# A change to a kernel

A Trainium2 kernel in Tile. Each change is traced through the code before it is run; then its result is given, and at the end why.

## The inputs

From the reference program:

~~~python
D_MODEL = 1024
BATCH = 1
SEQ = 1024
DEPTH = 1
CHUNK = 64
SUB = 16
N_SUB = CHUNK // SUB
EPS = 1e-6
A_HEADS = 8
A_DK = 128
A_KEY = A_HEADS * A_DK
A_DV = D_MODEL // A_HEADS
B_HEADS = 4
B_KEY = D_MODEL // 2
B_DK = B_KEY // B_HEADS
B_DV = D_MODEL // B_HEADS
B_RANK = 16
B_GATE_NORM = 16.0
C_HEADS = 8
C_DK = 128
C_KEY = C_HEADS * C_DK
C_DV = D_MODEL // C_HEADS
C_CONV = 4
C_QKV = 2 * C_KEY + D_MODEL
D_FF = 4 * D_MODEL
N_BRANCH = 3
SPLITS = (A_KEY, A_KEY, D_MODEL, D_MODEL,
          B_KEY, B_KEY, D_MODEL, B_RANK, D_MODEL,
          C_QKV, C_HEADS, C_HEADS, D_MODEL,
          N_BRANCH * D_MODEL)
N_IN = 2 * A_KEY + 2 * D_MODEL + 2 * B_KEY + 2 * D_MODEL + B_RANK + C_QKV + 2 * C_HEADS + D_MODEL + N_BRANCH * D_MODEL
_first_inputs = first_inputs
_narrow_inputs = first_inputs
D_MIX = D_MODEL
HEAD_DIM = 64
A_WIDTH = 3 * D_MIX // 8
A_HEADS_2 = A_WIDTH // HEAD_DIM
A_BLOCK = 128
B_WIDTH = 3 * D_MIX // 8
B_HEADS_2 = B_WIDTH // HEAD_DIM
def setup_inputs(seed=0):
    out = dict(first_inputs(seed))
    for name, value in second_inputs(seed + 1).items():
        if name != "x":
            out[name + "_2"] = value
    return out
def setup_inputs(seed=0):
    import zlib
    import numpy as np
    out = dict(_drawn_inputs(seed))
    spreads = {}
    factors = {'norm_mix_g_2': 8.0,
     'a_v_norm_g_2': 8.0,
     'a_spatial_w_2': 2.679,
     'a_spatial_b_2': 8.0,
     'b_conv_b_2': 8.0,
     'b_rg_w_2': 8.0,
     'b_rg_b_2': 64.0,
     'b_ig_w_2': 7.202,
     'b_ig_b_2': 64.0,
     'b_lambda_2': 4.785,
     'c_a_re_2': 64.0,
     'c_a_im_2': 39.048,
     'c_log_dt_2': 6.667,
     'c_b_re_2': 58.112,
     'c_b_im_2': 59.992,
     'c_c_re_2': 57.696,
     'c_c_im_2': 60.248,
     'c_glu_w_2': 7.092,
     'c_glu_b_2': 8.0,
     'mix_out_norm_g_2': 8.0,
     'norm_ffn_g_2': 8.0,
     'router_group_w_2': 4.708,
     'router_group_b_2': 8.0,
     'router_expert_w_2': 5.799,
     'router_expert_b_2': 64.0,
     'expert_w_gate_2': 4.708,
     'expert_w_up_2': 4.353,
     'expert_w_down_2': 4.366,
     'final_norm_g_2': 8.364}
    for name, (base, spread) in spreads.items():
        noise = np.random.default_rng([zlib.crc32(name.encode()), seed]).standard_normal(out[name].shape)
        drawn = base * np.exp(spread * noise) if base else spread * noise
        out[name] = jnp.asarray(drawn.astype(out[name].dtype))
    for name, factor in factors.items():
        out[name] = (out[name] * factor).astype(out[name].dtype)
    return out
~~~

## The kernel

This version passes the check below. Parts that the changes do not touch are left out, as marked.

~~~python
import math
from contextlib import ExitStack
import concourse.bass as bass
import concourse.tile as tile
from concourse import mybir
from concourse._compat import with_exitstack
import concourse._compat as _compat
def _quiet(msg, *args, **kwargs):
    pass
_compat.warn_once_per_call_stack = _quiet
_compat.log.warn_once_per_call_stack = _quiet
F32 = mybir.dt.float32
F32R = mybir.dt.float32r
I32 = mybir.dt.int32
U32 = mybir.dt.uint32
AF = mybir.ActivationFunctionType
OP = mybir.AluOpType
AX = mybir.AxisListType
PSUM = bass.MemoryType.PSUM
DRAM = bass.MemoryType.DRAM
POOL = mybir.EngineType.Pool
PE = mybir.EngineType.PE
T = 1024
D = 1024
NT = 8
EPS = 1e-6
PASSES = ((0, 0), (0, 1), (1, 0))
ORDER = [4 * g + j for j in range(4) for g in range(4)]
def bcast_rows(ap, n, parts=128):
    return bass.AP(tensor=ap.tensor, offset=ap.offset, ap=[[0, parts], [1, n]])
class Kern:
    PRI, PRC = 4000, 8000
    AHEAD = 6
# ... lines 34 to 40 stand in the diff
        s.ctx, s.tc, s.nc, s.A, s.out, s.dbg = ctx, tc, tc.nc, A, out, dbg or {}
        s.clk = 0.0
        s.cst = ctx.enter_context(tc.tile_pool(name="cst", bufs=1))
        s.dr = ctx.enter_context(tc.tile_pool(name="dr", bufs=1, space=DRAM))
        s.pp = ctx.enter_context(tc.tile_pool(name="pp", bufs=1, space=PSUM))
    def emit(s, name, ap, view=None):
# ... lines 47 to 63 left out
        return s.pp.tile([128, 512], F32, name="pl", tag="pl", bufs=2)
# ... lines 65 to 68 left out
    def consts(s):
        nc, cst = s.nc, s.cst
        with s.pool("cw") as w:
            fi = w.tile([128, 128], I32, name="fi")
            nc.gpsimd.iota(fi, pattern=[[1, 128]], base=0, channel_multiplier=0)
            pi = w.tile([128, 128], I32, name="pi")
            nc.gpsimd.iota(pi, pattern=[[0, 128]], base=0, channel_multiplier=1)
            xo = w.tile([128, 128], I32, name="xo")
            nc.vector.tensor_tensor(xo, fi, pi, op=OP.bitwise_xor)
            xf = w.tile([128, 128], F32, name="xf")
            nc.vector.tensor_copy(xf, xo)
            df = w.tile([128, 128], I32, name="df")
            nc.gpsimd.iota(df, pattern=[[1, 128]], base=0, channel_multiplier=-1)
# ... lines 82 to 92 left out
            nc.scalar.copy(s.oner, one)
# ... lines 94 to 97 left out
            for h in (1, 2, 4, 8, 16):
# ... lines 99 to 101 left out
                nc.vector.scalar_tensor_tensor(m, xf, float(2 * h), a, op0=OP.is_lt, op1=OP.mult)
# ... lines 103 to 105 left out
    def rsqrt(s, out, in_, scale, eps, n):
        nc = s.nc
        nc.vector.tensor_scalar(out, in_, scale, eps, op0=OP.mult, op1=OP.add)
        nc.gpsimd.tensor_tensor(out, out, s.mhalf[:out.shape[0], :n], op=OP.pow)
    def split(s, dst, src, n):
        s.nc.scalar.copy(dst[:, 0], src)
        s.nc.vector.tensor_sub(dst[:, 1], src, dst[:, 0].bitcast(F32))
    def piece(s, parts, k, at=None):
# ... lines 114 to 119 left out
        if at is None:
            at = s.wp, "wh", 3
        if isinstance(at, tuple):
            wp, tag, bufs = at
            w = wp.tile([128, 2, 512], F32R, name="wh", tag=tag, bufs=bufs)
        else:
            w = at
        rv = raw.rearrange("p (k n) -> p k n", k=k)[:, :, :off]
        wv = w.rearrange("p a (k n) -> p a k n", k=k)[:, :, :, :off]
        with s.tc.high_priority(s.PRI):
            s.nc.scalar.copy(wv[:, 0], rv)
            s.nc.vector.tensor_sub(wv[:, 1], rv, wv[:, 0].bitcast(F32))
        return w.rearrange("p a (k n) -> p a k n", k=k)
    def wcols(s, ap, *ranges, at=(None,) * 4):
        v = ap.rearrange("(k p) n -> p k n", p=128)
        return [s.piece([v[:, 2 * kp:2 * kp + 2, a:a + n] for a, n in ranges], 2, at[kp])
                for kp in range(4)]
    def run(s, gen):
        for _ in gen:
            pass
    def g_dense_ch(s, hT, W, evac, ths=(0, 1), ns=(0, 1)):
        acc = {}
        for kp in range(4):
            for n in ns:
                for th in ths:
# ... lines 145 to 147 left out
                    for k in range(2):
                        for i, (a, b) in enumerate(PASSES):
# ... lines 150 to 157 left out
    def g_dense_tok(s, hT, W, evac, tps=range(4)):
        acc = {}
        for kp in range(4):
            for tp in tps:
# ... lines 162 to 164 left out
                for j in range(2):
                    t = 2 * tp + j
                    for k in range(2):
                        for i, (a, b) in enumerate(PASSES):
# ... lines 169 to 188 left out
    def drive(s, blocks, queues):
        cur, state = None, [None] * len(queues)
        while True:
            best, moved = None, False
            for n, q in enumerate(queues):
                if state[n] is None:
                    if not q:
                        continue
                    state[n] = [q.pop(0), s.clk, None]
                st = state[n]
                if st[2] is not None:
                    if not st[2]():
                        continue
                    st[1:] = [max(st[1], s.clk), None]
                if st[1] > s.clk:
                    best = st[1] if best is None else min(best, st[1])
                    continue
                w = next(st[0], False)
                if w is False:
# ... lines 208 to 212 left out
            if moved:
                continue
            if cur is None:
                for i, (ok, fn) in enumerate(blocks[:s.AHEAD]):
                    if ok is None or ok():
# ... lines 218 to 220 left out
            if cur is not None:
                if next(cur, False) is False:
                    cur = None
            elif best is not None:
# ... lines 225 to 228 left out
    def to_T(s, src, dst, t4):
        nc = s.nc
        for g in range(2):
            pt = s.psl()
            for k in range(4):
                nc.tensor.transpose(pt[:, k * 128:(k + 1) * 128],
                                    src[:, (4 * g + k) * 128:(4 * g + k + 1) * 128], s.ident)
            pv = pt.rearrange("p (k t) -> p k t", k=4)
            hi = dst[:, 0, 4 * g:4 * g + 4, t4 * 128:(t4 + 1) * 128]
            nc.scalar.copy(hi, pv)
            nc.vector.tensor_sub(dst[:, 1, 4 * g:4 * g + 4, t4 * 128:(t4 + 1) * 128], pv,
                                 hi.bitcast(F32))
    def phase0(s, hT):
        nc, A = s.nc, s.A
        g = s.wk.tile([128, D], F32, name="gain0", tag="Gc", bufs=1)
        nc.scalar.dma_start(g, bcast_rows(A["ln_mix_pre"], D))
        x = A["x"][0].rearrange("(t p) d -> t p d", p=128)
        def norm(t):
            xt = (s.wc, s.wk)[t % 2].tile([128, D], F32, name="xt", tag=("wc", "ia")[t % 2], bufs=3)
            nc.sync.dma_start(xt, x[t])
            h = s.wc.tile([128, D], F32, name="h0", tag="ic", bufs=4)
            r = s.wk.tile([128, 1], F32, name="r0", tag="css", bufs=3)
            nc.scalar.activation(h, xt, AF.Square, accum_out=r)
            s.rsqrt(r, r, 1.0 / D, EPS, 1)
# ... lines 253 to 255 left out
        for t in range(NT):
            nxt = norm(t + 1) if t < NT - 1 else None
# ... lines 258 to 283 left out
    def units(s, hT, w_in, yT_d):
# ... lines 285 to 289 left out
        on = s.on
# ... lines 291 to 295 left out
        def gate(key, tag, off_g, off_m, onorm):
# ... lines 297 to 306 left out
        def first():
            free["ic"] -= 2
            free["ia"] -= 3
            P = P0
            W1 = s.wcols(w_in, (O["c_q"], 128), (O["c_k"], 128),
                         at=(V0[:, 0], V0[:, 1], (s.wk, "wa", 2), (s.wk, "wa", 2)))
# ... lines 313 to 329 left out
        for j in range(4):
            for hh in range(2):
                h = 2 * j + hh
                P = dict(h=h, j=j, hh=hh) if h else P0
# ... lines 334 to 378 left out
    def params1(s):
        nc, A, cst = s.nc, s.A, s.c1
        wk = s.wk
        rows = s.wc.tile([108, 128], F32, name="prow", tag="oc", bufs=1)
# ... lines 383 to 407 left out
        s.on = {}
# ... lines 409 to 412 left out
    def small1(s, hT, w_in, QB):
# ... lines 414 to 450 left out
        nc.scalar.activation(u, u, AF.Exp, scale=-1.0)
# ... lines 452 to 476 left out
        s.rows = s.dr.tile([2, 64, 128], F32, name="rows")
# ... lines 478 to 487 left out
    def decay_b(s):
# ... lines 489 to 493 left out
        for h in range(4):
# ... lines 495 to 497 left out
            for th in range(2):
# ... lines 499 to 501 left out
                mn.append(wk.tile([128, 512], F32, name="gmn", tag="tmp2", bufs=2))
# ... lines 503 to 527 left out
    def finish(s, y, po, cs, dv, G, gc, rho, osc, first):
# ... lines 529 to 533 left out
        nc.vector.tensor_reduce(ss[:, :n], sq[:, :n * dv].rearrange("p (c d) -> p c d", c=n),
                                axis=AX.X, op=OP.add)
# ... lines 536 to 552 left out
        if not first:
            yv = y[:, cs[0]:cs[0] + n, gc:gc + dv]
            nc.gpsimd.tensor_add(yv, yv, tmp[:, :n * dv].rearrange("p (c d) -> p c d", c=n))
    def gla(s, qkf, key, j, vc, dv, gc, osc, first, flush):
# ... lines 557 to 643 left out
        V = s.V
        S = None
        n = 512 // dv
        last = key == ("B", 3)
# ... lines 648 to 678 left out
        V = wk.tile([128, 8, 256], F32, name="V", tag="V", bufs=1)
# ... lines 680 to 728 left out
                o = wk.tile([128, 512], F32, name="yo", tag="te", bufs=s.B_TE)
# ... lines 730 to 737 left out
        nc.scalar.activation(acc, R, AF.Copy, scale=s.cw[:, 3, ci:ci + 1])
# ... lines 739 to 758 left out
    def tok_ss(s, src, keep, ss):
        nc, wk = s.nc, s.wk
        for g in range(2):
# ... lines 762 to 768 left out
            nc.vector.tensor_reduce(ss[:, 4 * g:4 * g + 4], sq.rearrange("p (c d) -> p c d", c=4),
                                    axis=AX.X, op=OP.add)
            yield s.W_T + (0.5 if keep is not None else 0.0)
    def prep_c(s, P):
# ... lines 773 to 779 left out
        be = s.wc.tile([128, 8, 128], F32, name="be", tag="be", bufs=1)
        nc.scalar.dma_start(be.rearrange("p c i -> p (c i)"), bcast_rows(s.rows[1, h * 8], T))
        E = s.wc.tile([128, 8, 128], F32, name="E", tag="E", bufs=1)
# ... lines 783 to 823 left out
    def prep_v(s, P):
        nc, wk = s.nc, s.wk
        h, v = P["h"], P["v"]
        P["B"] = B = s.wc.tile([128, 8, 128], F32, name="Bv", tag="wc", bufs=3)
# ... lines 828 to 835 left out
    def base_inverse(s):
# ... lines 837 to 840 left out
        X = s.wc.tile([128, 8, 32], F32, name="Xt", bufs=1)
# ... lines 842 to 853 left out
    def inverse(s, P):
# ... lines 855 to 859 left out
        X = s.wc.tile([128, 8, 128], F32, name="X", tag="br", bufs=1)
# ... lines 861 to 978 left out
        xt = pool.tile([128, D], F32, name="xr", tag="xr", bufs=2)
# ... lines 980 to 991 left out
    def phase2(s, yT_d, x1_d):
        nc, tc, A = s.nc, s.tc, s.A
        w = A["w_out"][0].rearrange("(k p) n -> p k n", p=128)
        yv = yT_d.rearrange("(k p) t -> p k t", p=128)
# ... lines 996 to 1025 left out
    def phase3(s, hT, x1_d, x2_d):
# ... lines 1027 to 1030 left out
        with s.pool("p3", "right") as pl, s.pool("p3a") as pa:
# ... lines 1032 to 1059 left out
            def rows(fb, nh, at=None):
                return [s.piece([dv[:, 2 * fb + k:2 * fb + k + 1, nh * 512:(nh + 1) * 512]], 1, at)
                        for k in range(2)]
            with s.pool("p3w", "right") as pw:
                at = ((pw, "wu", 8),) * 4
                s.dense_halves(hT, [expand(0, at), expand(1, at)])
            acc = pa.tile([128, 8, D], F32, name="acc")
            for fb in range(16 - s.LATE):
                if fb > 1:
                    s.dense_ch(hT, *expand(fb))
                for nh in range(2):
                    P = rows(fb, nh)
# ... lines 1072 to 1079 left out
            with s.pool("p3b") as pb:
                gp = s.gain(pb, "ln_mlp_post")
                gn = s.gain(pb, "norm_mix_g_2")
                P = [[rows(fb, nh, (pb, "wd", 4 * s.LATE - 2) if nh == 0 or fb < 15 else None)
# ... lines 1084 to 1099 left out
    def s5_tables(s, pl):
        nc, A, cst = s.nc, s.A, s.cst
        V = nc.vector
        src = pl.tile([8, 3, 2, 64], F32, name="s5src")
# ... lines 1104 to 1114 left out
        are, aim, dt = k[:, 0], k[:, 1], k[:, 2]
# ... lines 1116 to 1119 left out
        V.tensor_scalar(t, th, 0.15915494309189535, None, op0=OP.mult)
        V.tensor_scalar(t, t, 12582912.0, None, op0=OP.add)
        V.tensor_scalar(t, t, 12582912.0, None, op0=OP.subtract)
# ... lines 1123 to 1126 left out
        nc.scalar.activation(sh, th, AF.Sin, scale=0.5)
        nc.scalar.activation(em, ex, AF.Tanh, scale=0.5)
        nc.scalar.activation(t, ex, AF.Exp)
        V.scalar_tensor_tensor(em, t, 1.0, em, op0=OP.add, op1=OP.mult)
        s.r8 = cst.tile([128, 8], F32, name="r8")
        nc.scalar.activation(s.r8, ex, AF.Exp, scale=8.0)
        V.tensor_mul(c1, sh, sh)
        V.tensor_scalar(c1, c1, -2.0, None, op0=OP.mult)
        P = pl.tile([128, 2, 9, 8], F32, name="s5P")
        re1, im1 = k[:, 14], k[:, 15]
        V.scalar_tensor_tensor(re1, c1, 1.0, em, op0=OP.add, op1=OP.mult)
        V.tensor_add(re1, re1, c1)
        V.scalar_tensor_tensor(im1, em, 1.0, sn, op0=OP.add, op1=OP.mult)
# ... lines 1140 to 1161 left out
        B = pl.tile([128, 4, 8, 16], F32, name="s5B")
# ... lines 1163 to 1206 left out
        for g4 in range(4):
            ps = s.psl()
            for gi in range(4):
                g = g4 * 4 + gi
                gg, q = divmod(g, 8)
# ... lines 1212 to 1248 left out
    def phase4(s, hT, x2_d, x3_d, hn_d, next_pools):
        nc, tc, A = s.nc, s.tc, s.A
        pl = s.p4
# ... lines 1252 to 1257 left out
        def load_cols(name, n, k=1):
            t = pl.tile([128, k, n], F32, name=name.replace("_2", "p"))
            for i in range(k):
                src = A[name][0] if k == 1 else A[name][0][i]
                nc.scalar.dma_start(t[:, i], src.rearrange("(m p) -> p m", p=128))
            return t
        first = [e9("w9", F32R).rearrange("p a b c -> p (a b c)")[:, :2048]
                 .rearrange("p (n a c) -> p n a c", n=2, a=2) for _ in range(3)]
        first = [(f[:, 0], f[:, 1]) for f in first]
# ... lines 1267 to 1344 left out
        for e in range(2):
            src = A["a_spatial_b_2"][0]
# ... lines 1347 to 1411 left out
    def s5_front(s, pl, t4, e, cx):
        nc = s.nc
        V = nc.vector
# ... lines 1415 to 1420 left out
        X = e("s5X").rearrange("p a q n -> p (a q n)")[:, :2048].rearrange("p (g n) -> p g n", g=16)
        src = cxp_d.rearrange("g (q c) s n -> s c (g q) n", c=16)
# ... lines 1423 to 1452 left out
        V.tensor_tensor_scan(U[0], Rf, a, 0.0, op0=OP.mult, op1=OP.add)
        V.tensor_tensor_scan(U[1], Rf, b, 0.0, op0=OP.mult, op1=OP.add)
# ... lines 1455 to 1465 left out
        def back(dcol, glb):
# ... lines 1467 to 1473 left out
            y_d = s.dr.tile([8, 16, 16, 128], F32, name="s5y_d")
            for g4 in range(4):
                ps = s.psl()
                for gi in range(4):
                    g = g4 * 4 + gi
                    gg, q = divmod(g, 8)
                    o = ps[:, gi * 128:(gi + 1) * 128]
                    x = slice(gg * 64, gg * 64 + 64)
# ... lines 1482 to 1486 left out
                yo = pl.tile([128, 4, 128], F32, name="s5yo", tag="q2", bufs=3)
                nc.scalar.copy(yo, ps.rearrange("p (g n) -> p g n", g=4))
                nc.scalar.dma_start(y_d.rearrange("s c g n -> (s c) g n")[:, g4 * 4:g4 * 4 + 4], yo)
# ... lines 1490 to 1492 left out
            for g in range(2):
                yc = t4("s5yc")
                ycv = yc.rearrange("p (s n) -> p s n", s=8)
                for q in range(8):
                    nc.scalar.dma_start(ycv[q * 16:(q + 1) * 16],
                                        y_d.rearrange("s c g n -> g c s n")[g * 8 + q])
# ... lines 1499 to 1502 left out
                yg.append(yc)
            out = []
            for n in range(2):
                y = t4("s5out")
                yv = y.rearrange("p (n s) -> p s n", s=8)
                for th in range(2):
# ... lines 1509 to 1514 left out
                    nc.scalar.activation(tt, ps, AF.Tanh, scale=0.5, bias=glb[:, 0, n:n + 1])
                    V.scalar_tensor_tensor(yv[:, th * 4:(th + 1) * 4],
# ... lines 1517 to 1519 left out
                out.append(y)
            return out
        yield back
    def project(s, t4, e9, yA, yB, yC, x2_d, x3_d, hn_d, next_pools):
        nc, tc, A, pl = s.nc, s.tc, s.A, s.p4
        V = nc.vector
# ... lines 1526 to 1541 left out
        V.tensor_reduce(fold, s.ident.rearrange("p (j c) -> p c j", j=4)[:, :20], axis=AX.X, op=OP.add)
        lg = s.mo.tile([128, 8, 20], F32, name="lg")
        rn = pl.tile([128, 8], F32, name="rn")
        yT = [s.htile("y2T") for _ in range(2)]
        xv = x2_d.rearrange("(t p) d -> t p d", p=128)
        o1 = []
        def normed(Y, k0, scale, mul):
            acc = t4("ysq")
            for i, y in enumerate(Y):
# ... lines 1551 to 1558 left out
            r = pl.tile([128, 8], F32, name="yr", bufs=3)
            s.rsqrt(r, ps[:, :8], scale, EPS, 8)
            if mul != 1.0:
                V.tensor_scalar(r, r, mul, None, op0=OP.mult)
            for k, y in enumerate(Y, k0):
                for th in range(2):
                    x = slice(th * 512, (th + 1) * 512)
                    hi = yT[th][:, 0, k]
                    nc.scalar.activation(hi, y[:, x], AF.Copy, scale=g[:, k:k + 1])
# ... lines 1568 to 1572 left out
        def add(o, ps, r, t):
            with tc.high_priority(s.PRI):
                V.scalar_tensor_tensor(o, ps, r[:, t:t + 1], o, op0=OP.mult, op1=OP.add)
        def partial(ks, r):
            for cb in range(4):
                x = slice(cb * 256, (cb + 1) * 256)
                acc = [s.psd() for _ in range(4)]
                for kk in (ks[:2], ks[2:]):
                    if not kk:
                        continue
                    W = s.piece([w[:, kk[0]:kk[-1] + 1, x]], len(kk))
                    for t in range(8):
                        o = acc[t // 2][:, t % 2 * 256:(t % 2 + 1) * 256]
                        for n, k in enumerate(kk):
                            for i, (a, b) in enumerate(PASSES):
# ... lines 1588 to 1594 left out
        for t in range(8):
            o1.append(t4("o1"))
# ... lines 1597 to 1600 left out
        PA = [e9("pA", F32R).rearrange("p a b c -> p (a b c)")[:, :2048]
              .rearrange("p (n a c) -> p n a c", n=2, a=2) for _ in range(3)]
# ... lines 1603 to 1608 left out
        nc.scalar.dma_start(gn, bcast_rows(A["norm_ffn_g_2"], D))
        s.route_consts()
        H = {}
        def norm(t):
            with tc.high_priority(s.PRI):
                x = o1[t]
                nc.sync.dma_start(x3_d.rearrange("(t p) d -> t p d", p=128)[t], x)
# ... lines 1616 to 1618 left out
                s.rsqrt(rn[:, t:t + 1], ss, 1.0 / D, EPS, 1)
                V.scalar_tensor_tensor(h, x, rn[:, t:t + 1], gn, op0=OP.mult, op1=OP.mult)
                nc.sync.dma_start(hn_d.rearrange("(t p) d -> t p d", p=128)[t], h)
        def turn(t):
            with tc.high_priority(s.PRI):
                x, hT = o1[t], t4("hnT").rearrange("p (k t) -> p k t", k=8)
                for gg in range(2):
                    pt = s.psl()
                    for k in range(4):
                        nc.tensor.transpose(pt[:, k * 128:(k + 1) * 128],
                                            x[:, (4 * gg + k) * 128:(4 * gg + k + 1) * 128], s.ident)
                    nc.scalar.copy(hT[:, 4 * gg:4 * gg + 4], pt.rearrange("p (k t) -> p k t", k=4))
            H[t] = hT
        L = {}
        def logits(t):
            with tc.high_priority(s.PRI):
# ... lines 1635 to 1640 left out
                nc.scalar.copy(L[t], ps[:, :128])
# ... lines 1642 to 1647 left out
        def tl(name, *shape, dt=F32):
            n = math.prod(shape)
            if off[1] is None or off[0] + n > 1024:
# ... lines 1651 to 1655 left out
            if len(shape) > 1:
                k = dict(zip("abc", shape))
# ... lines 1658 to 1660 left out
        with tc.manual_schedule(engines={PE}):
            for t in range(10):
                if t < 8:
                    x = o1[t]
                    for nh in range(2):
                        ps = s.psd()
                        for k in range(3):
                            for i, (a, b) in enumerate(PASSES):
# ... lines 1669 to 1673 left out
                    if t >= 2:
                        logits_sum(t - 2)
                        if t - 2 in (s.ROUTE - 1, s.ROUTE + 1):
                            next(early)
# ... lines 1678 to 1686 left out
    def route_consts(s):
        nc, mo = s.nc, s.mo
        def iota(name, n, pattern, base, mul):
            t = mo.tile([128, n], F32, name=name)
            nc.gpsimd.iota(t, pattern=pattern, base=base, channel_multiplier=mul,
                           allow_small_or_imprecise_dtypes=True)
            return t
        s.iof = iota("iof", 128, [[1, 128]], 0, 0)
        s.tokf = iota("tokf", 16, [[1024, 2], [128, 8]], 1, 1).rearrange("p (i t) -> p i t", i=2)
        s.taken = mo.tile([128, 16], F32, name="taken")
# ... lines 1697 to 1702 stand in the diff
        n = hi - lo
        io = s.iof[:, None, :16]
        i4 = io[:, :, :4].to_broadcast([128, n, 4])
        scr = tl("rscr", n, 4)
        sc1 = tl("rsc1", n)
        def first_max(x, mx, oh):
            V.tensor_reduce(mx, x, axis=AX.X, op=OP.max)
            V.tensor_tensor(scr, x, mx[:, :, None].to_broadcast([128, n, 4]), op=OP.is_lt)
            V.scalar_tensor_tensor(scr, scr, 8.0, i4, op0=OP.mult, op1=OP.add)
            V.tensor_reduce(sc1, scr, axis=AX.X, op=OP.min)
# ... lines 1713 to 1720 left out
        V.tensor_reduce(gw, ge, axis=AX.X, op=OP.add)
# ... lines 1722 to 1727 left out
        V.tensor_reduce(es, pr.rearrange("p t (g e) -> p t e g", g=4), axis=AX.X, op=OP.add)
# ... lines 1729 to 1732 left out
        OH = [tl("OH", n, 16) for _ in range(2)]
        for oh, o in zip(OH, (o1, o2)):
# ... lines 1735 to 1748 left out
        if hi == 8:
            nc.tensor.matmul(ps[:, 128:144], s.ones, C[:, n], start=True, stop=True,
                             skip_group_check=True)
            s.cnt = s.mo.tile([128, 16], I32, name="cnt")
            V.tensor_copy(s.cnt, ps[:, 128:144])
            s.form = s.mo.tile([128, 16], I32, name="form")
# ... lines 1755 to 1763 left out
        dq = tl("dq", 2, n, dt=I32)
        df = tl("destf", 2, n)
        for i in range(2):
            V.tensor_mul(pr, OH[i], rk)
            V.tensor_reduce(df[:, i], pr, axis=AX.X, op=OP.add)
        V.tensor_copy(dq, df)
        di = tl("di", 2, 2 * n, dt=I32)
        dv = di.rearrange("p a (i t) -> p a i t", i=2)
        V.tensor_scalar(dv[:, 0], dq, 127, None, op0=OP.bitwise_and)
# ... lines 1773 to 1790 left out
        if hi == 8:
            s.slots = s.mo.tile([128, 128], I32, name="slots")
            V.tensor_scalar(s.slots, tb, -1.0, None, op0=OP.add)
        p = tl("rp", n)
        V.tensor_sub(p, m2, m1)
        nc.scalar.activation(p, p, AF.Exp)
        V.tensor_scalar(m1, p, 1.0, None, op0=OP.add)
        V.reciprocal(m1, m1)
        V.tensor_mul(s.gate[:, 0, lo:hi], m1, gw)
        V.tensor_mul(s.gate[:, 1, lo:hi], s.gate[:, 0, lo:hi], p)
        V.tensor_reduce(p, M.rearrange("p t (g e) -> p t e g", g=4)[:, :, 3], axis=AX.X, op=OP.add)
# ... lines 1802 to 1813 stand in the diff
        for kind, q, *i in list(s.at)[len(P):n]:
            late = len(P) % sum(s.B_RW) >= s.B_RW[0]
            i = i[0] if i else 0
            k = 4 if kind == "w" and i < 4 else 2
# ... lines 1818 to 1826 stand in the diff
                      for w in ("expert_w_gate_2", "expert_w_up_2")]
            elif kind == "w":
                vs = [rows("expert_w_down_2", ORDER[q])[:, 2 * i - 8:2 * i - 6]]
            n1 = t.shape[-1] // max(len(vs), 1)
            for j, v in enumerate(vs):
                if after is not None:
                    s.nc.vector.tensor_copy(t[:, 0, j * n1:j * n1 + 1], after[:, 0:1])
                s.nc.sync.dma_start(t[..., j * n1:(j + 1) * n1], v)
            P.append(t)
    def part(s, *k):
        return s.parts[s.at[k]]
    def weight(s, q, i):
        if i < 16:
            return s.part("w", q, i // 4)[:, i % 4]
        k, nh = divmod(i - 16, 2)
        return s.part("w", q, 4 + k // 2)[:, k % 2, nh * 512:(nh + 1) * 512]
    def moe(s, hn_d, x3_d, y_d):
# ... lines 1844 to 1857 stand in the diff
                nc.scalar.activation(junk, x, AF.Square, accum_out=rs)
                s.rsqrt(rs, rs, 1.0 / D, EPS, 1)
            def put(x, idx):
                d = nc.gpsimd.indirect_dma_start(
                    out=s.out, out_offset=bass.IndirectOffsetOnAxis(ap=idx, axis=0), in_=x,
                    in_offset=None, bounds_check=T - 1, oob_is_err=False)
# ... lines 1864 to 1879 stand in the diff
                    out=x, out_offset=None, in_=hn_d, in_offset=bass.IndirectOffsetOnAxis(
                        ap=(ifull if full else ia)[:n, o:o + 1], axis=0),
                    **({} if full else dict(bounds_check=T - 1, oob_is_err=False)))
            def gather(e, b, tag, bufs):
                x = pl.tile([128, D], F32, name="xg", tag=tag, bufs=bufs)
                fetch(e, b, x, True)
                return x
            def turn(x, xT):
                for g in range(2):
# ... lines 1889 to 1894 left out
                    nc.scalar.copy(hi, pv)
                    V.tensor_sub(xT[:, 1, 4 * g:4 * g + 4], pv, hi.bitcast(F32))
            def turn_half(x, xT, p):
                pt = s.psl()
                for k in range(8):
                    nc.tensor.transpose(pt[:, k * 64:(k + 1) * 64], x[p:p + 64, k * 128:(k + 1) * 128],
                                        s.ident[p:p + 64, p:p + 64])
                pv = pt.rearrange("p (k t) -> p k t", k=8)
                nc.scalar.copy(xT[:, :, :64], pv)
                V.tensor_sub(xT[:, :, 64:], pv, xT[:, :, :64].bitcast(F32))
            def cut(q, i):
# ... lines 1906 to 1945 stand in the diff
                        h = pl.tile([128, 10, 64], F32R, name="ehH", tag="ehH", bufs=1)
                        nc.scalar.copy(h[:, 4::5], s.ident.rearrange("p (a t) -> p a t", a=2))
                    else:
                        h = pl.tile([128, 2, 4, 128], F32R, name="ehT", tag="ehT", bufs=2)
                    B.append((xT, b, half, h, []))
                def bank(half, w):
                    return s.psd() if alone or not half else (s.pss, s.pst)[w]()
                def piece(i):
                    return ring[i % s.B_PC]
                def done(i):
# ... lines 1956 to 1958 left out
                    elif nxt is not None:
                        cut(nxt, n - 24)
                    for f in steps.get(i, ()):
                        f()
                def gate_up(blk, fh, k):
                    xT, _, half, _, P = blk
                    w = piece(8 * fh + k)
                    if len(P) == fh:
                        P.append(bank(half, fh))
                    if half:
# ... lines 1969 to 1971 left out
                    else:
                        for i, (a, c) in enumerate(PASSES):
                            nc.tensor.matmul(P[fh], xT[:, a, k], w[:, c], start=(k == 0 and i == 0),
                                             stop=(k == 7 and i == 2))
                def unit(blk, fh):
                    _, _, half, hT, P = blk
                    with tc.high_priority(s.PRI):
                        g, u = P[fh][:, :256], P[fh][:, 256:]
                        if half:
                            t = pl.tile([128, 512], F32, name="th", tag="yoh", bufs=1)
                            nc.scalar.copy(t[:, :256], g)
                            V.tensor_copy(t[:, 256:], u)
                        else:
                            t = pl.tile([128, 256], F32, name="et", tag="et", bufs=3)
                            nc.scalar.activation(t, g, AF.Tanh, scale=0.5)
                            V.scalar_tensor_tensor(t, t, 1.0, g, op0=OP.add, op1=OP.mult)
                            V.scalar_tensor_tensor(t, t, 0.5, u, op0=OP.mult, op1=OP.mult)
                    def turned():
# ... lines 1990 to 1994 left out
                        if half:
# ... lines 1996 to 2000 left out
                            nc.scalar.activation(y, g, AF.Tanh, scale=0.5)
# ... lines 2002 to 2004 left out
                        hi, lo = [hT[:, 5 * fh + i:5 * fh + i + 3:2] if half else hT[:, i, 2 * fh:2 * fh + 2]
                                  for i in range(2)]
                        nc.scalar.copy(hi, pv)
# ... lines 2008 to 2012 left out
                for blk in B:
                    for k in range(s.LEAD):
                        gate_up(blk, 0, k)
                        if blk is B[-1]:
                            done(k)
                turns = []
                for i in range(s.LEAD, 16):
                    if i == 8:
                        turns = [unit(blk, 0) for blk in B[::-1]]
                    for blk in B:
# ... lines 2023 to 2026 left out
                turns = [unit(blk, 1) for blk in B[::-1]]
                tail()
                Q = [[] for _ in B]
                def down(j, k, nh):
                    _, _, half, hT, _ = B[j]
                    if len(Q[j]) == nh:
                        Q[j].append(bank(half, nh))
                    w = piece(16 + 2 * k + nh)
                    for i, (a, c) in enumerate(PASSES):
                        r = 2 * k + k // 2 + a
                        h = hT[:, r:r + 2].rearrange("p a t -> p (a t)") if half else hT[:, a, k]
                        nc.tensor.matmul(Q[j][nh], h, w[:, c], start=(k == 0 and i == 0),
                                         stop=(k == 3 and i == 2))
                for n, (k, nh) in enumerate(((0, 0), (1, 0), (0, 1), (1, 1), (2, 0), (2, 1), (3, 0), (3, 1))):
                    for j in range(len(B)):
                        down(j, k, nh)
# ... lines 2043 to 2072 stand in the diff
            X = [X[0] + [pl.tile([128, D], F32, name=f"xg1{i}"), xg2] for i in range(2)]
            def fetch_all(q):
                e, xs = ORDER[q], X[q % 2]
                form[q] = nc.values_load(s.form[0:1, e:e + 1], min_val=0, max_val=4)
                c = cnt[q] = nc.values_load(s.cnt[0:1, e:e + 1], min_val=0, max_val=1024)
                fetch(e, 0, xs[0], q < 2)
                for i in tc.Switch({POOL: form[q]}, 5) if q >= 2 else (0,):
# ... lines 2080 to 2088 left out
                turn(X[q % 2][0], XT)
            nop = lambda: None
            with tc.manual_schedule(engines={POOL, PE}):
                fetch_all(0)
                s.load(sum(s.B_RW), X[0][0])
                ready(0)
# ... lines 2095 to 2101 stand in the diff
                        fetch_all(q + 1)
                    c = cnt[q]
                    e = ORDER[q]
                    b0 = (XT, 0, False, nop)
                    b1 = (XT1, 1, False, lambda: turn(X[q % 2][1], XT1))
                    def later(b, last):
                        xs = [gather(e, b + i, "yo2", 2) for i in range(2)]
                        body(q, [(XT, b, False, lambda: turn(xs[0], XT)),
                                 (XT1, b + 1, False, lambda: turn(xs[1], XT1))],
                             nxt if last else q, tail if last else nop)
# ... lines 2112 to 2118 left out
                    def run(*specs):
                        return lambda: body(q, specs, nxt, tail)
                    def half(xT, i):
                        return xT, i, True, lambda: turn_half(X[q % 2][i], xT, 64 * (q % 2) if i == 2 else 0)
                    forms = (many, run(b0, b1, half(XT2, 2)), run(b0, b1), run(b0, half(XTH, 1)), run(b0))
                    for i in tc.Switch(form[q], 5):
                        forms[i]()
# ... lines 2126 to 2135 stand in the diff
            s.wp = ds.enter_context(s.pool("wp"))
            s.hp = ds.enter_context(s.pool("hp"))
            yT_d = s.phase1()
            s.second(ds, yT_d, x1_d, x2_d, x3_d, hn_d, y_d)
    def second(s, ds, yT_d, x1_d, x2_d, x3_d, hn_d, y_d):
        with ExitStack() as es:
            s.mo = es.enter_context(s.pool("mo", "right"))
# ... lines 2143 to 2153 stand in the diff
                s.load(s.EARLY)
            with s.pool("p4e", "right") as s.p4e, s.pool("p4", "right") as s.p4:
                s.phase4(hT, x2_d, x3_d, hn_d, next_pools)
            s.rw.append(es.enter_context(s.pool("rwb")))
            s.moe(hn_d, x3_d, y_d)
_INS = [
# ... lines 2160 to 2168 left out
def kernel(**inputs):
# ... lines 2170 to 2174 left out
    for name in _INS:
        a = _np.ascontiguousarray(inputs[name])
        arrays[f"in_{name}_dram"] = a
        args[name] = nc.dram_tensor(f"in_{name}_dram", a.shape, mybir.dt.from_np(a.dtype),
                                    kind="ExternalInput").ap()
    out = nc.dram_tensor("out_0_dram", (1, T, D), F32, kind="ExternalOutput").ap()
# ... lines 2181 to 2185 left out
~~~

## The check

Each version is built for the chip and then run in the instruction-level simulator with its race detector on. The run must end, and the outputs must be finite and agree with the reference within bounds. A version can fail by a data race, a semaphore race, a deadlock, NaN or inf, wrong values, a read of memory that it has not written, or a refusal by the build. The simulator fills memory that was never written with NaN and refuses most reads of bytes that still belong to an earlier tile. Tile gives a tile its slot at its first write; tiles of one tag take their slots in the order in which the code first writes them, while other ready work may be reordered; a deadlock over slots is found when the kernel is built.

## Change 1, to the kernel above

~~~diff
--- before.py
+++ after.py
@@ -34,7 +34,7 @@
     W_Q0, W_LV, W_S, W_FI, W_T, W_H, W_BI = 2.79, 2.35, 1.0, 4.5, 1.69, 1.6, 40.0
     W_FL, W_PC, W_R, W_FB, W_F0, W_D = 15.6, 16.93, 1.0, 21.76, 20.0, 5.0
     B_RAW, B_TE, LATE, B_RW, ROUTE, EARLY = 2, 2, 2, (10, 4), 4, 6
-    F_G, F_A, F_T = 5, 15, ((2, 8, 14), (10, 16, 22))
+    F_G, F_T, TILES = 5, (4, 7, 11), (0, 1, 2, 1)
     T_A, T_B, LEAD = 10, 2, 4
     POOLCUT, B_PC = (10, 13, 19, 22), 6
     def __init__(s, ctx, tc, A, out, dbg):
@@ -1697,6 +1697,9 @@
         nc.vector.memset(s.taken, 0.0)
         s.gate = mo.tile([128, 2, 8], F32, name="gate")
         s.rest = mo.tile([128, 8], I32, name="rest")
+        s.dump = mo.tile([128, 128], I32, name="dump")
+        nc.gpsimd.iota(s.dump.rearrange("p (e b) -> p e b", b=8), pattern=[[0, 16], [128, 8]], base=1,
+                       channel_multiplier=1)
     def route(s, lg, lo, hi, tl):
         nc, tc = s.nc, s.tc
         V = nc.vector
@@ -1802,12 +1805,8 @@
         V.scalar_tensor_tensor(p, p, 1024.0, s.tokf[:, 0, lo:hi], op0=OP.mult, op1=OP.add)
         V.tensor_scalar(s.rest[:, lo:hi], p, -1.0, None, op0=OP.add)
         if hi == 8:
-            gg = s.mo.tile([128, 2, 8, 2], F32, name="gg")
-            for i in range(2):
-                V.tensor_copy(gg[:, i, :, 0], s.gate[:, i])
-                V.tensor_copy(gg[:, i, :, 1], s.gate[:, 1 - i])
-            nc.sync.dma_start(s.gate_d.rearrange("(i t p) c -> p (i t) c", p=128, i=2),
-                              gg.rearrange("p i t c -> p (i t) c"))
+            nc.sync.dma_start(s.gate_d.rearrange("(i t p) c -> p (i t c)", p=128, i=2),
+                              s.gate.rearrange("p i t -> p (i t)"))
     def load(s, n, after=None):
         A, P = s.A, s.parts
         rows = lambda name, e: A[name][0][e].rearrange("(k p) n -> p k n", p=128)
@@ -1818,9 +1817,7 @@
             t = s.rw[late].tile([128, k, 2048 // k], F32, name="part", tag="rw", bufs=s.B_RW[late])
             vs = []
             if kind == "x":
-                vs = [s.x3v[:, 2 * q - 24:2 * q - 22]]
-            elif kind == "y":
-                vs = [s.yv[:, q::8]]
+                vs = [s.x3v[:, 2 * q:2 * q + 2]]
             elif kind == "w" and i < 4:
                 f, r = divmod(i, 2)
                 vs = [rows(w, ORDER[q])[:, 4 * r:4 * r + 4, f * 256:(f + 1) * 256]
@@ -1844,14 +1841,14 @@
         nc, tc, A = s.nc, s.tc, s.A
         V = nc.vector
         with s.pool("me") as pl:
-            ia, ir = pl.tile([128, 128], I32, name="ia"), s.slots
+            ia, ir = [pl.tile([128, 128], I32, name=n) for n in ("ia", "ir")]
             ifull = pl.tile([128, 128], I32, name="ifull")
-            last = s.slots.rearrange("p (g e b) -> p g e b", g=4, e=4)[:, :, 3]
-            own, oth = [pl.tile([128, 4, 8], I32, name=n) for n in ("own", "oth")]
-            V.tensor_single_scalar(own, last, 2 * T - 1, op=OP.bitwise_and)
-            V.tensor_single_scalar(oth, own, T, op=OP.bitwise_xor)
-            for v, m in ((ifull, T - 1), (ia, 3 * T - 1), (ir, 4 * T - 1)):
+            own = pl.tile([128, 128], I32, name="own")
+            for v, m in ((ifull, T - 1), (ia, 3 * T - 1), (own, 2 * T - 1)):
                 V.tensor_single_scalar(v, s.slots, m, op=OP.bitwise_and)
+            V.tensor_single_scalar(ir, s.slots, 0, op=OP.is_lt)
+            V.tensor_tensor(ir, ir, s.dump, op=OP.mult)
+            V.tensor_tensor(ir, ir, ifull, op=OP.add)
             gf = pl.tile([128, D], F32, name="gf")
             nc.scalar.dma_start(gf, bcast_rows(A["final_norm_g_2"], D))
             def ss_rms(rs, x, junk):
@@ -1864,16 +1861,13 @@
                 tc.add_to_no_dep_group("out", d.ins)
                 tc.declare_no_dep(d.ins, group="out", reason="rows of the output are disjoint")
             def rest(t):
-                x, y = s.part("x", 12 + t // 2)[:, t % 2], s.part("y", t)
-                rs = []
-                def add():
-                    for i in range(2):
-                        V.scalar_tensor_tensor(x, y[:, i], s.gate[:, i, t:t + 1], x, op0=OP.mult, op1=OP.add)
-                def scale():
-                    rs.append(pl.tile([128, 1], F32, name="rs", tag="rs", bufs=4))
-                    ss_rms(rs[0], x, y[:, 0])
-                    V.scalar_tensor_tensor(x, x, rs[0], gf, op0=OP.mult, op1=OP.mult)
-                return add, scale, lambda: put(x, s.rest[:, t:t + 1])
+                x = s.part("x", t // 2)[:, t % 2]
+                rs = pl.tile([128, 1], F32, name="rs", tag="rs", bufs=4)
+                def sums():
+                    junk = pl.tile([128, D], F32, name="junk", tag="yo2", bufs=2)
+                    ss_rms(rs, x, junk)
+                return (sums, lambda: V.scalar_tensor_tensor(x, x, rs, gf, op0=OP.mult, op1=OP.mult),
+                        lambda: put(x, s.rest[:, t:t + 1]))
             def fetch(e, b, x, full=False):
                 n, o = x.shape[0], 8 * e + b
                 nc.gpsimd.indirect_dma_start(
@@ -1906,40 +1900,29 @@
                 x, w = s.weight(q, i), ring[i % s.B_PC]
                 nc.scalar.copy(w[:, 0], x)
                 (nc.gpsimd if i in s.POOLCUT else V).tensor_sub(w[:, 1], x, w[:, 0].bitcast(F32))
-            def others(q, specs):
-                E, adds = [], []
+            def get(q, specs):
                 for j, (_, b, half, _) in enumerate(specs):
-                    if j == 2:
-                        for add in adds:
-                            add()
-                        adds = []
                     m = 64 if half else 128
-                    o, c = ORDER[q] * 8 + b, ORDER[q] // 4
-                    y = pl.tile([m, D], F32, name="yr", tag="yo2", bufs=2)
-                    g = pl.tile([128, 2], F32, name="gr", tag="gr", bufs=3)
-                    x = s.part("f", q)[:m, j] if j < 2 else pl.tile([m, D], F32, name="xr", tag="yo2", bufs=2)
-                    for d, src, i in ((x, x3_d, ifull[:m, o:o + 1]), (g[:m], s.gate_d, own[:m, c, b:b + 1]),
-                                      (y, y_d, oth[:m, c, b:b + 1])):
+                    o, x = ORDER[q] * 8 + b, None
+                    g = pl.tile([m, 1], F32, name="gr", tag="gr", bufs=3)
+                    loads = [(g, s.gate_d, own)]
+                    if q >= 12:
+                        x = s.part("f", q)[:m, j] if j < 2 else pl.tile([m, D], F32, name="xr", tag="yo2", bufs=2)
+                        loads.append((x, x3_d, ifull))
+                    for d, src, i in loads:
                         nc.gpsimd.indirect_dma_start(
                             out=d, out_offset=None, in_=src,
-                            in_offset=bass.IndirectOffsetOnAxis(ap=i, axis=0))
-                    E.append((x, g))
-                    adds.append(lambda x=x, y=y, g=g, m=m: V.scalar_tensor_tensor(
-                        x, y, g[:m, 1:2], x, op0=OP.mult, op1=OP.add))
-                return E, adds
+                            in_offset=bass.IndirectOffsetOnAxis(ap=i[:m, o:o + 1], axis=0))
+                    yield x, g
             def body(q, specs, nxt, tail):
                 alone = len(specs) == 1
                 B, E, steps = [], [], {}
-                if q >= 12:
-                    def get():
-                        e, adds = others(q, specs)
-                        E.extend(e)
-                        steps.setdefault(s.F_A, []).extend(adds)
-                    steps = {s.F_G: [get]}
-                    if nxt != q:
-                        for j, at in enumerate(s.F_T):
-                            for f, n in zip(rest(2 * q - 24 + j), at):
-                                steps.setdefault(n, []).append(f)
+                steps = {s.F_G: [lambda: E.extend(get(q, specs))]}
+                if q >= 12 and nxt != q:
+                    n = sum(s.TILES[:q - 12])
+                    for t in range(2 * n, 2 * n + 2 * s.TILES[q - 12]):
+                        for f, at in zip(rest(t), s.F_T):
+                            steps.setdefault(at + 3 * (t - 2 * n), []).append(f)
                 for xT, b, half, prep in specs:
                     prep()
                     if half:
@@ -2043,30 +2026,26 @@
                     done(16 + 2 * k + nh)
                     if n >= (s.T_B if alone else 1) and turns:
                         turns.pop(0)()
-                if E:
-                    for (_, b, half, _, _), p, (x, g) in zip(B, Q, E):
-                        m = 64 if half else 128
-                        for j in range(2):
-                            xh = x[:, j * 512:(j + 1) * 512]
-                            V.scalar_tensor_tensor(xh, p[j][:m], g[:m, 0:1], xh, op0=OP.mult, op1=OP.add)
-                        rs = pl.tile([128, 1], F32, name="rs", tag="rs", bufs=4)[:m]
-                        junk = pl.tile([m, D], F32, name="junk", tag="yo2", bufs=2)
-                        ss_rms(rs, x, junk)
-                        V.scalar_tensor_tensor(x, x, rs, gf[:m], op0=OP.mult, op1=OP.mult)
-                        o = ORDER[q] * 8 + b
-                        put(x, ia[:m, o:o + 1])
-                    return
-                for (_, b, half, _, _), p in zip(B, Q):
+                for (_, b, half, _, _), p, (x, g) in zip(B, Q, E):
                     m = 64 if half else 128
-                    yo = pl.tile([m, D], F32, name="yo", tag="yoh" if half else "yo2", bufs=1 if half else 2)
-                    nc.scalar.copy(yo[:, :512], p[0][:m])
-                    V.tensor_copy(yo[:, 512:], p[1][:m])
                     o = ORDER[q] * 8 + b
-                    d = nc.gpsimd.indirect_dma_start(
-                        out=y_d, out_offset=bass.IndirectOffsetOnAxis(ap=ir[:m, o:o + 1], axis=0),
-                        in_=yo, in_offset=None, bounds_check=2 * T - 1, oob_is_err=False)
-                    tc.add_to_no_dep_group("y", d.ins)
-                    tc.declare_no_dep(d.ins, group="y", reason="rows of y_d are disjoint")
+                    if x is None:
+                        yo = pl.tile([m, D], F32, name="yo", tag="yoh" if half else "yo2", bufs=1 if half else 2)
+                        nc.scalar.activation(yo[:, :512], p[0][:m], AF.Copy, scale=g)
+                        V.tensor_scalar(yo[:, 512:], p[1][:m], g, None, op0=OP.mult)
+                        d = nc.gpsimd.indirect_dma_start(
+                            out=y_d, out_offset=bass.IndirectOffsetOnAxis(ap=ir[:m, o:o + 1], axis=0),
+                            in_=yo, in_offset=None, compute_op=OP.add, bounds_check=2 * T - 1)
+                        tc.add_to_no_dep_group(f"y{q}", d.ins)
+                        tc.declare_no_dep(d.ins, group=f"y{q}", reason="rows of an expert are disjoint")
+                        continue
+                    for j in range(2):
+                        xh = x[:, j * 512:(j + 1) * 512]
+                        V.scalar_tensor_tensor(xh, p[j][:m], g, xh, op0=OP.mult, op1=OP.add)
+                    rs = pl.tile([m, 1], F32, name="rs", tag="rs", bufs=4)
+                    ss_rms(rs, x, pl.tile([m, D], F32, name="junk", tag="yo2", bufs=2))
+                    V.scalar_tensor_tensor(x, x, rs, gf[:m], op0=OP.mult, op1=OP.mult)
+                    put(x, ia[:m, o:o + 1])
             cnt, form = {}, {}
             X = [[pl.tile([128, D], F32, name="xg0")] for _ in range(1)] * 2
             xg2 = pl.tile([128, D], F32, name="xg2")
@@ -2095,7 +2074,8 @@
                 for i in range(s.B_PC):
                     cut(0, i)
                 for q in range(16):
-                    s.load(s.at["w", q, 0] + sum(s.B_RW))
+                    n = s.first[q] + sum(s.B_RW)
+                    s.load(n if q >= 12 else min(n, s.at["x", 0]))
                     nxt = None if q == 15 else q + 1
                     tail = nop if q == 15 else (lambda: ready(q + 1))
                     if q < 15:
@@ -2126,10 +2106,10 @@
     def main(s):
         nc, tc = s.nc, s.tc
         dt = lambda n, *sh: s.dr.tile(list(sh), F32, name=n)
-        x3_d, hn_d = (dt(n, T, D) for n in ("x3_d", "hn_d"))
+        x1_d, hn_d = (dt(n, T, D) for n in ("x1_d", "hn_d"))
         y_d = dt("y_d", 2 * T, D)
-        x1_d, x2_d = y_d[:T], y_d[T:]
-        s.gate_d = dt("gate_d", 2 * T, 2)
+        x3_d, x2_d = y_d[:T], y_d[T:]
+        s.gate_d = dt("gate_d", 2 * T, 1)
         with ExitStack() as ds:
             s.c1 = ds.enter_context(s.pool("c1"))
             s.consts()
@@ -2143,11 +2123,13 @@
             hT = s.phase2(yT_d, x1_d)
             hT = s.phase3(hT, x1_d, x2_d)
             s.parts, s.rw, s.at = [], [], {}
+            s.first, tiles = [], iter(range(4))
             for q in range(16):
-                for k in [("w", q, i) for i in range(6)] + ([] if q < 12 else [
-                        ("f", q), ("x", q), ("y", 2 * q - 24), ("y", 2 * q - 23)]):
+                s.first.append(len(s.at))
+                for k in ([("x", next(tiles)) for _ in range(s.TILES[q - 12])] if q >= 12 else []) + [
+                        ("w", q, i) for i in range(6)] + ([("f", q)] if q >= 12 else []):
                     s.at[k] = len(s.at)
-            s.x3v, s.yv = (v.rearrange("(n p) d -> p n d", p=128) for v in (x3_d, y_d))
+            s.x3v = x3_d.rearrange("(n p) d -> p n d", p=128)
             def next_pools():
                 ds.close()
                 s.rw.append(es.enter_context(s.pool("rwa")))
~~~

### Trace

1. The hunks, in order.
- Constants: `F_A` goes, `F_T` becomes `(4, 7, 11)`, and `TILES = (0, 1, 2, 1)` is added.
- `route_consts`: new `s.dump`, int32 [128,128], filled by a GpSimd iota.
- `route`: `gg` goes; `s.gate` is stored straight into `gate_d`, now [2T,1].
- `load`: kind "y" goes and "x" is indexed from 0.
- `moe` head: `ir` and `own` become full [128,128] tiles and `s.slots` is no longer masked in place.
- `rest`: no adds; the junk tile moves to tag `yo2`.
- `others` becomes `get`, run for every q.
- End of `body`: for q<12 the scatter into `y_d` adds, with group `y{q}`.
- Load limit: `s.first` and a cap at `s.at["x", 0]`.
- `main`: `x3_d, x2_d = y_d[:T], y_d[T:]`, and `x1_d` gets its own tile.
- `second`: the order of `s.at`.

2. The index tables. `tokf` has base 1 and slots are `tb - 1`, so a filled slot holds i*1024+token. The old masks (4T-1 with bound 2T-1, 3T-1 with bound T-1) skip an empty slot only if bit 11 is set after masking; -1 gives 4095 and 3071. The lines that fill `tb` are left out, but -1 fits the printed -1 offset.
- Filled: `is_lt` gives 0, so `ir` = token, in 0..1023, a row of `x3_d`.
- Empty: `is_lt` gives 1 and `ifull` is 1023. `dump` is 1 + p + 128*b, in 1..1024, so `ir` is 1024..2047. All values are far below 2^24, so the fp32 arithmetic of the Vector engine is exact.

3. Does any row repeat within one scatter? The Trainium skill's DMA page says duplicates in one accumulating DMA lose addends. Valid rows are distinct tokens of one expert. Dump rows differ by p inside a block and by 128*b between blocks, and lie above 1023. They are unique over the whole expert, so the declared independence inside `y{q}` is true. The largest index is 2047, equal to the bound, so default out-of-bounds handling never fires.

4. Can two experts accumulate one token row at once? A token picks two experts, which may share row `token` now that the i bit is dropped. The group name contains q, so scatters of q=0 and q=1 are in different groups and keep the ordinary dependence on `y_d`. The same page warns that an accumulate beside another access loses writes unless the earlier semaphore is awaited; that dependence supplies the wait.

5. Are the accumulated bytes initialised? Rows 0..1023 are `x3_d`, written by `nc.sync.dma_start(x3_d.rearrange("(t p) d -> t p d", p=128)[t], x)` for t=0..7. Rows 1024..2047 are `x2_d`, read by phase 4 as its residual and so already written. Dump rows receive finite products and are not read after phase 4. An empty slot reads its gate at -1 & 2047 = 2047, a real row of `gate_d`. Could empty input rows be NaN? For q<2 the gather is `full`, which supplies real rows of `hn_d`; later bounded gathers leave earlier finite rows. Closed.

6. Does the `x1_d` move break phases 2 and 3? `x1_d` is a fresh DRAM tile of the size `x3_d` had; both users take it by parameter. `x3_d` now starts at offset 0 of `y_d`, so gathers from it need no base offset.

7. The arithmetic. Experts 4g+3 come at q=12..15. Before that, gated outputs of all others are added to `x3`. The old `own`/`oth` pair existed only for e=3, pairing the other choice through xor T. Now a token with an e=3 expert gathers `x3`, already holding its other expert, and adds `p*g`. A token without one is normalised by `rest`. `s.rest` adds 1024*p, so tokens with an e=3 expert are out of bounds there. Each row is put once, with the full sum.

8. `gate_d`: row i*1024+t*128+p receives `gate[p,i,t]`, and `own` reads row i*1024+token. Consistent. The group `(i t c)` ends in c of size 1, which adds no element; i and t merge as 1024 = 8*128. Element-sized DMA runs also occur in `load_cols`, and the DMA page describes them as one descriptor per element: slow but lawful. 2048 elements stay far from 65,535 per engine.

9. Part numbering. q=12: w 72..77, f 78. q=13: x0 79, w 80..85, f 86. q=14: x1,x2 87,88, w 89..94, f 95. q=15: x3 96, w 97..102, f 103. The load limits are q=11: min(80,79)=79; q=12: 86; q=13: 93; q=14: 101; q=15: all 104. So x0 is loaded at q=12, after body 11's scatter in program order, and no write to `x3_d` follows. `cut(nxt, ...)` needs the first weights of the next expert: 80 and 81 are there at q=12, 89 and 90 at q=13, 97 and 98 at q=14.

10. Could tag `rw` deadlock, since f is first written in the body, after later parts? Index mod 14 below 10 is the ten-slot pool.
- q=12: 72..77, 79, 84, 85 take nine slots, f 78 the tenth; 80..83 fill the four.
- q=13: 79, 84, 85, 87..92 make nine, f 86 the tenth.
- q=14: 87..93 and 98..100 make ten; 94, 96, 97 and f 95 make four.
Everything else has its last use in an earlier body. No first write waits for a release behind it.

11. Steps. q=13 handles t=0,1; q=14 t=2..5; q=15 t=6,7. In q=14 the last offset gives 11+9 = 20, under the last `done(23)`. `F_G` = 5 fills E before the closing loop. The body of `done` is partly left out, but its `steps.get(i, ())` loop is shown outside the cut branches. For "many", `nxt` equals q except on the last trip, so `rest` runs once.

12. Tags in a body. `gr` has three slots for at most three gates, each released by the closing loop before the next `get`. In `yo2`, junk of t0 precedes `xr` of a third block; `xr` holds one slot and every junk takes the other in turn. `rs` has four slots; the q=14 tiles are released at scaling. The `gather` pair of "many" is turned in `prep`, before `get`. No cycle is found.

13. Operands. `activation(yo[:, :512], p[0][:m], AF.Copy, scale=g)` takes a [m,1] SBUF scale. `tensor_scalar` has one PSUM tensor and a pointer scalar, and the skill's PSUM rule does not count pointer scalars. The accumulating DMA is fp32 to fp32 on GpSimd, the side where the DMA page permits accumulation.

14. Space. `dump` adds 512 bytes and `gg` drops 128; `ir` and `own` add 1024 against 256 for the old pair. Growth is about 1.1 KiB per partition at most; the total cannot be formed.

15. Forecast: no fault was followed to a failure. The riskiest access is the accumulating scatter into `x3_d`; it is closed by the per-expert group `f"y{q}"` and the unique `dump` rows. Residual doubt rests on space, the `(i t c)` regrouping and the left-out slot-filling lines. A pass is expected.

Verdict before the run: it passes the check (chance of passing: 78 in 100).

### Result

The version passed the check.

## Why change 1 passed

A near version deadlocked:

~~~text
DeadlockException: Deadlock detected!
Tile th_60852 (needed by I-60853, InstTensorCopy from kernel.py::1965) is waiting for a slot of tag 'yoh' of pool 'me' (bufs=1); all of that tag's slots are held by xr_60825.
If the tiles on a line above must be live at the same time, raise bufs= for their tag or give some of them another tag.
  line 2162, in kernel: with tile.TileContext(nc, schedule_with_timeline_sim=True) as tc:
~~~

From that version to this one:

~~~diff
--- before.py
+++ after.py
@@ -1908,5 +1908,5 @@
                     loads = [(g, s.gate_d, own)]
                     if q >= 12:
-                        x = s.part("f", q)[:m, j] if j < 2 else pl.tile([m, D], F32, name="xr", tag="yoh", bufs=1)
+                        x = s.part("f", q)[:m, j] if j < 2 else pl.tile([m, D], F32, name="xr", tag="yo2", bufs=2)
                         loads.append((x, x3_d, ifull))
                     for d, src, i in loads:
@@ -2036,5 +2036,5 @@
                         d = nc.gpsimd.indirect_dma_start(
                             out=y_d, out_offset=bass.IndirectOffsetOnAxis(ap=ir[:m, o:o + 1], axis=0),
-                            in_=yo, in_offset=None, compute_op=OP.add)
+                            in_=yo, in_offset=None, compute_op=OP.add, bounds_check=2 * T - 1)
                         tc.add_to_no_dep_group(f"y{q}", d.ins)
                         tc.declare_no_dep(d.ins, group=f"y{q}", reason="rows of an expert are disjoint")
@@ -2075,5 +2075,6 @@
                     cut(0, i)
                 for q in range(16):
-                    s.load(s.first[q] + sum(s.B_RW))
+                    n = s.first[q] + sum(s.B_RW)
+                    s.load(n if q >= 12 else min(n, s.at["x", 0]))
                     nxt = None if q == 15 else q + 1
                     tail = nop if q == 15 else (lambda: ready(q + 1))
~~~

The easiest place to break was the slot for the third block's `xr`. `get` runs at step `F_G` = 5 and gathers x3 rows into it. It stays live until `put(x, ia[:m, o:o + 1])`, after the closing loop has added `p[j][:m]`, the down results.

A half block's `unit`, from i == 8, needs `th`, tag `yoh`, `bufs=1`. The down matmuls need the `hT` that this unit's turn produces. With `xr` also in `yoh`, `th` waits for `xr`, and `xr` waits for work behind `th`. The message names the first half: `th_60852` waits for `yoh` of pool `me`, held by `xr_60825`. The second half follows from the code. The q is not printed.

This version writes `tag="yo2", bufs=2`, as the earlier kernel did for `xr`. `th` then has `yoh` alone in q >= 12, since the only other `yoh` user in the printed lines, `yo`, exists only where `x is None`. In `yo2`, `xr` keeps one slot; each `junk` uses the other and is finished with after its sum of squares. The first `rest` junk is at step 4, before `xr`; the others follow at 7 or later.

The deciding rule is Tile's one-slot tag rule, from the code and the message. The other differing lines were not run separately.

On a chip. No chip run of this version is shown, and a pass in the simulator leaves that open.

The trace in hindsight. The forecast was right. Step 12 decided it: it gives `xr` one `yo2` slot and every `junk` the other. It did not mention `th` or `yoh`, the tag at stake in the near version. Recounted: parts 72 to 103, load limits 79, 86, 93, 101, 104, last rest step 20, growth of the tiles that step 14 lists 1152 bytes.

Steps 2, 5 and 11 leaned partly on left-out lines: the filling of `tb`, the rest of `fetch_all`, and parts of `done` and the "many" form. The pass settles, for the build and simulator, the doubts over space, the `(i t c)` regrouping and slot filling.

To carry over. When a tile that lives to the end of a body takes a shared tag, list that tag's other users and check that another slot is there for any that must be first written after the tile's first write and before its release; with `bufs=1`, one such user is a deadlock.
